# A change to a kernel

A Trainium2 kernel in Tile for eight cores. Each change is traced through the code before it is run; then its result is given, and at the end why.

## The inputs

From the reference program:

~~~python
D_MODEL = 1024
BATCH = 1
SEQ = 512
DEPTH = 2
GRID_W = 64
CTX_LEN = 256
EPS = 1e-6
N_MOD = 6
ATTN_HEADS = 8
ATTN_KV_HEADS = 2
HEAD_DIM = 64
AXIS_DIM = HEAD_DIM // 2
ROPE_THETA = 10000.0
Q_BLOCK = 128
SSM_HEADS = 8
SSM_HEAD_DIM = 64
SSM_D_INNER = SSM_HEADS * SSM_HEAD_DIM
SSM_GROUPS = 2
SSM_STATE = 64
SSM_CONV_W = 3
SSM_CHUNK = 128
SSM_CONV_DIM = SSM_D_INNER + 2 * SSM_GROUPS * SSM_STATE
Q_DIM = ATTN_HEADS * HEAD_DIM
KV_DIM = ATTN_KV_HEADS * HEAD_DIM
IDX_K = Q_DIM
IDX_V = IDX_K + KV_DIM
IDX_Z = IDX_V + KV_DIM
IDX_XBC = IDX_Z + SSM_D_INNER
IDX_DT = IDX_XBC + SSM_CONV_DIM
IN_PROJ_DIM = IDX_DT + 2 * SSM_HEADS
MIX_OUT_DIM = Q_DIM + SSM_D_INNER
SC_CONV_W = 3
FFN_HIDDEN = -(-(8 * D_MODEL) // (3 * 256)) * 256
N_EVEN = (DEPTH + 1) // 2
N_ODD = DEPTH // 2
kernel_name = "hybrid_gqa_ssd_shortconv_dit_block"
~~~

The reference program's inputs, by name, type and shape, before any split over the cores:

~~~text
x: bfloat16 [1, 512, 1024]
c: bfloat16 [1, 1024]
ctx: bfloat16 [1, 256, 1024]
c_ctx: bfloat16 [1024]
ada_w: bfloat16 [2, 1024, 6144]
ada_b: bfloat16 [2, 6144]
norm_mix: bfloat16 [2, 1024]
norm_ffn: bfloat16 [2, 1024]
ffn_w_gate: bfloat16 [2, 1024, 2816]
ffn_w_up: bfloat16 [2, 1024, 2816]
ffn_w_down: bfloat16 [2, 2816, 1024]
hy_w_in: bfloat16 [1, 1024, 2064]
hy_q_norm: bfloat16 [1, 64]
hy_k_norm: bfloat16 [1, 64]
hy_conv_w: bfloat16 [1, 3, 768]
hy_conv_b: bfloat16 [1, 768]
hy_dt_bias: bfloat16 [1, 2, 8]
hy_a_log: bfloat16 [1, 2, 8]
hy_d_skip: bfloat16 [1, 8]
hy_ssm_norm: bfloat16 [1, 512]
hy_w_out: bfloat16 [1, 1024, 1024]
sc_w_in: bfloat16 [1, 1024, 3072]
sc_conv_w: bfloat16 [1, 3, 1024]
sc_w_out: bfloat16 [1, 1024, 1024]
final_norm: bfloat16 [1024]
~~~

## The kernel

This version passes the check below. Parts that the changes do not touch are left out, as marked.

~~~python
from contextlib import ExitStack
import numpy as np
import concourse.bass as bass
from concourse import mybir
BF = mybir.dt.bfloat16
F32 = mybir.dt.float32
AF = mybir.ActivationFunctionType
OP = mybir.AluOpType
AX = mybir.AxisListType
NWARM = 8
G8 = [list(range(8))]
EPS = 1e-6
ALL = ("core_a", "core_b", "hbm")
SHARE = {
    "YOA": "wo", "YOB": "sco", "H2A": "Hl", "wgu1": "wa2", "wd1": "wa1", "scw": "W", "H3A": "H1A", "H3B": "H1B",
    "part0A": "pT", "slots0A": "wa0", "part0B": "rope", "slots0B": "sel",
    "part1A": "pT", "slots1A": "wa0", "part1B": "rope", "slots1B": "sel",
    "sgA": "rq", "sgB": "vds", "gbs": "qc1", "usA": "qg", "usB": "WG", "yoA": "qc2", "MB0": "tmp0",
    "hidA": "qsq", "hidB": "bxT", "x3A": "x0A", "x3B": "x0B",
}
def input_shard_spec():
    return {
# ... lines 23 to 33 left out
def rope_tables():
    t = np.arange(512)
    row, col = (t // 64).astype(np.float32), (t % 64).astype(np.float32)
    inv = (1.0 / (10000.0 ** (np.arange(0, 32, 2, dtype=np.float32) / np.float32(32)))).astype(np.float32)
    ang = np.concatenate([row[:, None] * inv, col[:, None] * inv], -1).astype(np.float32)
    f = (np.arange(128) % 64) // 2
    return np.concatenate([np.cos(ang).T[f], np.sin(ang).T[f]], 1).astype(np.float32)
def constants():
    i = np.arange(128)
    upper = (i[:, None] <= i[None, :]).astype(np.float32)
    lower = (i[:, None] >= i[None, :]).astype(np.float32)
    return np.concatenate([upper, lower], 1)
def row_selectors():
    sel = np.zeros((48, 15, 128), np.float32)
    for p in range(3):
        for c in range(4):
            f, b = p * 16 + c, p * 16 + 4 + c
            sel[f, 0, :] = sel[b, 1, :] = 1.0
            sel[f, 2, 0:64] = sel[b, 2, 64:128] = 1.0
            sel[p * 16 + 8 + c, 3 + c, :] = sel[p * 16 + 12 + c, 7 + c, :] = 1.0
            sel[f, 11 + c, :] = sel[b, 11 + c, :] = 1.0
    return sel.reshape(48, 1920)
def small_constants():
    i = np.arange(128)
    blk = (i[:, None] // 64 == i[None, :] // 64).astype(np.float32)
    rot = np.zeros((128, 128), np.float32)
    e = np.arange(0, 128, 2)
    rot[e + 1, e] = -1.0
    rot[e, e + 1] = 1.0
    up = i[:, None] <= i[None, :]
    lo = i[:, None] >= i[None, :]
    masks = [np.where(m, 0.0, -1e30).astype(np.float32) for m in (up, lo)]
    tok = (i[:, None] % 32 == i[None, :] % 32).astype(np.float32)
    return np.concatenate([np.eye(128, dtype=np.float32), blk, rot] + masks + [tok], 1)
class InOrder:
    def __init__(self, tc, engine):
        self.tc, self.engine, self.strict = tc, engine, True
    def __getattr__(self, name):
        method = getattr(self.engine, name)
        def call(*args, **kwargs):
            ins = method(*args, **kwargs)
            return self.tc.keep_in_program_order(ins) if self.strict else ins
        return call
def kernel(tc, ins, outs):
    nc = tc.nc
    P = nc.gpsimd
    PE, V, S = InOrder(tc, nc.tensor), InOrder(tc, nc.vector), InOrder(tc, nc.scalar)
    PE.strict = False
# ... lines 82 to 92 left out
    ):
        psa = front.enter_context(tc.psum_pool(name="psa", bufs=4))
        psb = front.enter_context(tc.psum_pool(name="psb", bufs=2))
        def T(shape, dt, name):
            return sb.tile(shape, dt, name=SHARE.get(name, name))
        def bank():
            return psa.tile([128, 512], F32, name="bank")
        def bankb():
            return psa.tile([128, 1024], BF, name="bank")
        def bank2():
            return psb.tile([128, 1024], F32, name="bank2")
        def table(name):
            S.preload_act_table_set(name)
        def warm(ps, n):
            for _ in range(n):
                tc.keep_in_program_order(PE.matmul(ps, onesb[:], warmb[:], start=True, stop=True))
        LOGEXP, SILU = "natural_log_exp_and_others", "silu_and_others"
        dma, dma2 = InOrder(tc, nc.sync).dma_start, S.dma_start
        def after(load, ins):
            tc.add_manual_dep(
                load.ins,
                ins.ins.name,
                mybir.DependencyInfo(mybir.DependencyClass.Sync, mybir.DependencyReason.DATA),
                reason="bulk load behind an exchange",
            )
        def gather(pieces, kind="repeat"):
            outs_ = [p[1] for p in pieces]
            with tc.collective(replica_groups=G8, shared_outs=outs_, sems=len(pieces)) as cc:
                for (make, o, i, pat), sem in zip(pieces, cc.sems):
                    if make is not None:
                        make()
                    inc = cc.remote_dma_broadcast_einops(o, i, remote_sem=sem, **{kind: pat})
                    cc.wait_inc(sem, inc, acquire=[o])
                return cc.last_trigger
        table(LOGEXP)
        wa0 = T([128, 2048], BF, "wa0")
        dma(out=wa0[:], in_=ins["ada_w"][0, :, 0:2048])
# ... lines 130 to 135 left out
        dma(out=xr[64:96], in_=ins["ctx"][0])
        pid = nc.sync.partition_id()
        grp = pid // 4
        dma(out=xr[0:64], in_=ins["x"][0, bass.ds(pid * 64, 64), :])
# ... lines 140 to 144 left out
        W = T([128, 8, 450], BF, "W")
        dma(out=W[:, :, 0:64], in_=wv[:, :, bass.ds(pid * 64, 64)])
        dma(out=W[:, :, 64:128], in_=wv[:, :, bass.ds(grp * 64 + 512, 64)])
        dma(out=W[:, :, 128:192], in_=wv[:, :, bass.ds(grp * 64 + 640, 64)])
# ... lines 149 to 152 left out
        P.dma_start(out=vec2[19:20, 0:64], in_=ins["hy_q_norm"][:, :])
        P.dma_start(out=vec2[19:20, 64:128], in_=ins["hy_k_norm"][:, :])
        P.dma_start(out=vec2[32:40, 64:128], in_=ins["hy_ssm_norm"][0].rearrange("(r p) -> r p", p=64))
        bs = T([128, 8], BF, "bs")
        P.dma_start(out=bs[:, 0:2], in_=ins["hy_dt_bias"][0].rearrange("a b -> (a b)").partition_broadcast(128))
        P.dma_start(out=bs[:, 2:4], in_=ins["hy_a_log"][0].rearrange("a b -> (a b)").partition_broadcast(128))
        P.dma_start(out=bs[:, 4:5], in_=ins["hy_d_skip"][0].partition_broadcast(128))
# ... lines 160 to 162 left out
        dma(out=oh[:], in_=oh_d[bass.ds(pid, 1), :].rearrange("a b -> (a b)").partition_broadcast(128))
        dma(out=W[:, :, 194:258], in_=wv[:, :, bass.ds(grp * 64 + 1792, 64)])
        dma(out=W[:, :, 258:322], in_=wv[:, :, bass.ds(pid * 64 + 1280, 64)])
        dma(out=vec2[8:11, 0:64], in_=cw[:, bass.ds(grp * 64 + 512, 64)])
        dma(out=vec2[8:11, 64:128], in_=cw[:, bass.ds(pid * 64, 64)])
        dma(out=vec2[11:12, 0:64], in_=cb[:, bass.ds(grp * 64 + 512, 64)])
        dma(out=vec2[11:12, 64:128], in_=cb[:, bass.ds(pid * 64, 64)])
        dma(out=vec2[12:15, 0:64], in_=cw[:, bass.ds(grp * 64 + 640, 64)])
        dma(out=vec2[15:16, 0:64], in_=cb[:, bass.ds(grp * 64 + 640, 64)])
        dma(out=vec2[15:16, 64:128], in_=cb[:, bass.ds(grp * 64 + 640, 64)])
        dma(out=vec2[16:19], in_=ins["sc_conv_w"][0][:, bass.ds(pid * 128, 128)])
        eyeb, blk, rotm, nfb, nbb, tokb = (csbt[:, i * 128 : i * 128 + 128] for i in range(6))
        onesb = T([128, 128], BF, "onesb")
        V.memset(onesb[:], 1.0)
        onesf = T([128, 128], F32, "onesf")
        V.memset(onesf[:], 1.0)
        warmb = T([128, 512], BF, "warmb")
        V.memset(warmb[:], 1.0)
        epst = T([128, 1], F32, "epst")
        V.memset(epst[:], EPS)
        def rsqrt(dst, src, n):
            S.activation(dst, src, AF.Ln, bias=epst[0 : dst.shape[0]], scale=1.0 / n)
            S.activation(dst, dst, AF.Exp, scale=-0.5)
        ce = T([128, 2], F32, "ce")
        S.activation(ce[:], cc2[:], AF.Exp, scale=-1.0)
        V.tensor_scalar_add(ce[:], ce[:], 1.0)
        V.reciprocal(ce[:], ce[:])
        cs = T([128, 2], BF, "cs")
        V.tensor_tensor(cs[:], cc2[:], ce[:], OP.mult)
        pa = bank()
        for j in range(16):
            PE.matmul(pa[:, 2 * j : 2 * j + 2], wa0[:, j * 128 : j * 128 + 128], cs[:], start=True, stop=True)
        ma = T([128, 32], F32, "ma")
        after(w_first, V.tensor_copy(ma[:], pa[:, 0:32]))
        junk = T([96, 1024], BF, "junk")
        ssx = T([96, 1], F32, "ssx")
        S.activation(junk[:], xr[:], AF.Square, accum_out=ssx[:])
        rsx = T([96, 1], F32, "rsx")
        rsqrt(rsx[:], ssx[:], 1024)
        dfull = T([96, 96], F32, "dfull")
        V.tensor_scalar(dfull[:], eyeb[0:96, 0:96], rsx[:], None, OP.mult)
# ... lines 204 to 208 left out
        for k in range(8):
            PE.matmul(xps[:, k * 64 : k * 64 + 64], xr[0:64, k * 128 : k * 128 + 128], eyeb[0:64, 0:64], start=True, stop=True)
        x0 = [T([128, 8, 32], F32, "x0" + "AB"[h]) for h in range(2)]
        for h in range(2):
# ... lines 213 to 217 left out
        MA = T([128, 8, 32], F32, "MA")
        gather([(None, MA[:], ma[:], "R p f -> S p R f")])
        PE.strict = True
        xn = bank2()
        xnv = xn[:].rearrange("p (k t) -> p k t", k=8)
# ... lines 223 to 230 left out
        mo = T([128, 2, 8, 2], F32, "mo")
        V.tensor_reduce(mo[:].rearrange("p m k w -> p (m k w)"), MA[:].rearrange("p r f -> p f r"), AX.X, OP.add)
        S1 = T([128, 8, 2], F32, "S1")
        B1 = T([128, 8, 2], F32, "B1")
        V.tensor_tensor(S1[:], mo[:, 1], b1[:].unsqueeze(2).to_broadcast([128, 8, 2]), OP.add)
        V.tensor_tensor(S1[:], S1[:], nmix[:, 0, :].unsqueeze(2).to_broadcast([128, 8, 2]), OP.mult)
        V.tensor_tensor(B1[:], mo[:, 0], adab[:, 0, 0, :].unsqueeze(2).to_broadcast([128, 8, 2]), OP.add)
        ho = T([128, 8, 96], BF, "ho")
        Hl = T([128, 8, 8, 64], BF, "Hl")
# ... lines 240 to 242 left out
        def h0(k0, k1, w):
            a, b, Hd = ((0, 64, Hl), (64, 96, Hc))[w]
            def f():
                n = [128, k1 - k0, b - a]
                V.tensor_tensor(tmp0[:, k0:k1, a:b], xnv[:, k0:k1, a:b], S1[:, k0:k1, w : w + 1].to_broadcast(n), OP.mult)
                h0_done.append(V.tensor_tensor(ho[:, k0:k1, a:b], tmp0[:, k0:k1, a:b], B1[:, k0:k1, w : w + 1].to_broadcast(n), OP.add))
            return f, Hd[:, k0:k1], ho[:, k0:k1, a:b], "R p k f -> S p k R f"
        trig0 = gather([h0(0, 2, 0), h0(0, 4, 1), h0(2, 4, 0), h0(4, 6, 0), h0(4, 8, 1), h0(6, 8, 0)])
        rope = T([128, 1024], F32, "rope")
        after(dma(out=rope[:, 0:512], in_=rope_d[:, 0:512]), h0_done[-1])
        dma(out=W[:, :, 322:386], in_=wv[:, :, bass.ds(grp * 64 + 1920, 64)])
        dma(out=W[:, :, 386:450], in_=wv[:, :, bass.ds(pid * 64 + 768, 64)])
        dma(out=rope[:, 512:1024], in_=rope_d[:, 512:1024])
        cstt = T([128, 256], F32, "cstt")
        dma(out=cstt[:], in_=cst_d[:])
        sel = T([48, 15, 128], BF, "sel")
        dma(out=sel[:].rearrange("p r n -> p (r n)"), in_=sel_d[:])
        wa1 = T([128, 4096], BF, "wa1")
        wa2 = T([128, 6144], BF, "wa2")
        for j in range(2):
            dma(out=wa1[:, j * 2048 : j * 2048 + 2048], in_=ins["ada_w"][0, :, 2048 + j * 2048 : 4096 + j * 2048])
        for j in range(3):
            dma(out=wa2[:, j * 2048 : j * 2048 + 2048], in_=ins["ada_w"][1, :, j * 2048 : j * 2048 + 2048])
        wo = T([128, 8, 1024], BF, "wo")
        wgu, wd = [], []
        def load_up(l):
            wgu.append(T([128, 2, 8, 352], BF, f"wgu{l}"))
            first = dma(out=wgu[l][:, 0], in_=ins["ffn_w_gate"][l].rearrange("(k p) n -> p k n", p=128))
            dma(out=wgu[l][:, 1], in_=ins["ffn_w_up"][l].rearrange("(k p) n -> p k n", p=128))
            return first
        def load_down(l):
            wd.append(T([128, 3, 1024], BF, f"wd{l}"))
            first = dma(out=wd[l][:, 0:2, :], in_=ins["ffn_w_down"][l, 0:256].rearrange("(k p) n -> p k n", p=128))
            dma(out=wd[l][0:96, 2, :], in_=ins["ffn_w_down"][l, 256:352])
            return first
        dma(out=wo[0:64], in_=ins["hy_w_out"][0, 0:512].rearrange("(r p) n -> p r n", p=64))
        dma(out=wo[64:128], in_=ins["hy_w_out"][0, 512:1024].rearrange("(r p) n -> p r n", p=64))
        load_up(0)
        upf, lof = cstt[:, 0:128], cstt[:, 128:256]
        rcos, rsin = rope[:, 0:512], rope[:, 512:1024]
        wdm = T([128, 8, 2, 8], F32, "wdm")
        V.tensor_tensor(wdm[:], wdt[:], oh[:].unsqueeze(1).unsqueeze(1).to_broadcast([128, 8, 2, 8]), OP.mult)
        wds = T([128, 8, 2], F32, "wds")
        V.tensor_reduce(wds[:], wdm[:], AX.X, OP.add)
        V.tensor_copy(W[:, :, 192:194], wds[:])
        pl = T([128, 514], BF, "pl")
# ... lines 289 to 302 left out
        vtv = vtp[:, 0:396].rearrange("p (t n) -> p t n", t=6)
        lat = lambda k: Hl[:, k].rearrange("p r f -> p (r f)")
        ctx_ = lambda k: Hc[:, k].rearrange("p r f -> p (r f)")
        def in_qk(k):
            PE.matmul(qkp[:], W[:, k, 0:128], lat(k), start=(k == 0), stop=(k == 7))
            PE.matmul(qkc, W[:, k, 0:128], ctx_(k), start=(k == 0), stop=(k == 7))
        def in_v(k):
            for i in range(6):
                tok = lat(k)[:, i * 128 : i * 128 + 128] if i < 4 else ctx_(k)[:, (i - 4) * 128 : (i - 3) * 128]
                PE.matmul(vtv[:, i, :], tok, W[:, k, 128:194], start=(k == 0 and i == 0), stop=(k == 7), skip_group_check=True)
        def in_bx(k):
            PE.matmul(bxl[:], W[:, k, 194:322], lat(k), start=(k == 0), stop=(k == 7))
            PE.matmul(bxc, W[:, k, 194:322], ctx_(k), start=(k == 0), stop=(k == 7))
        def in_cz(k):
            PE.matmul(czp[:], W[:, k, 322:450], lat(k), start=(k == 0), stop=(k == 7))
# ... lines 318 to 323 left out
            in_bx(k)
        in_v(0)
        v2 = T([128, 40], F32, "v2")
        v2p = vtp[:, 420:460]
        PE.matmul(v2p, vec2[:], eyeb[0:40, 0:40], start=False, stop=True, skip_group_check=True)
        V.tensor_copy(v2[:], v2p)
        eye = T([128, 128], F32, "eye")
        P.tensor_copy(eye[:], eyeb)
        toks = T([128, 128], F32, "toks")
        P.tensor_copy(toks[:], tokb)
        V.tensor_scalar(v2[0:64, 19:20], v2[0:64, 19:20], 0.125, None, OP.mult)
        def diags(name, np_, col, dup=1):
            t = T([np_, 3, dup, np_], BF, name)
            for j in range(3):
                for w in range(dup):
                    V.tensor_scalar(t[:, j, w, :], eyeb[0:np_, 0:np_], v2[0:np_, col + j : col + j + 1], None, OP.mult)
            return t[:].rearrange("p j w n -> p j (w n)")
        dgl = diags("dgl", 128, 8)
        dgz = diags("dgz", 64, 12, 2)
# ... lines 343 to 353 left out
        S.activation(qsq[:, 512:768], qkc, AF.Square)
        PE.matmul(nq[:, 0:512], blk, qsq[:, 0:512], start=True, stop=True)
        PE.matmul(nq[:, 512:768], blk, qsq[:, 512:768], start=True, stop=True)
        for k in range(6, 8):
            in_v(k)
# ... lines 359 to 364 left out
        rot = bank()
        PE.matmul(rot[:], rotm, qg[:, 0:512], start=True, stop=True)
        dtr = T([128, 6, 2], F32, "dtr")
        V.tensor_tensor(dtr[:], vtv[:, :, 64:66], bs[:, 0:2].unsqueeze(1).to_broadcast([128, 6, 2]), OP.add)
        dta = T([128, 6, 2], F32, "dta")
        V.scalar_tensor_tensor(dta[:], dtr[:], -1.0, dtr[:], OP.mult, OP.max)
        rq = T([128, 768], F32, "rq")
        rsqrt(rq[:], nq[:, 0:768], 64)
        S.activation(dta[:], dta[:], AF.Exp, scale=-1.0)
        S.activation(dta[:], dta[:], AF.Ln, bias=onesf[:, 0:1])
        qc2 = T([128, 512], F32, "qc2")
        V.tensor_tensor(qc2[:], rot[:], rsin, OP.mult)
        V.tensor_tensor(qc2[:], qc2[:], qc1[:], OP.add)
        dt = T([128, 6, 2], F32, "dt")
        lnd = T([128, 6, 2], F32, "lnd")
        da = T([128, 6, 2], F32, "da")
        V.scalar_tensor_tensor(dt[:], dtr[:], 0.0, dta[:], OP.max, OP.add)
        V.tensor_scalar(lnd[:], dt[:], 1e-18, None, OP.max)
        V.scalar_tensor_tensor(da[:], dt[:], -1.0, na[:].unsqueeze(1).to_broadcast([128, 6, 2]), OP.mult, OP.mult)
        V.tensor_tensor(kT[0:64, 0:512], qc2[64:128], rq[64:128, 0:512], OP.mult)
        P.tensor_tensor(kT[0:64, 512:768], qg[64:128, 512:768], rq[64:128, 512:768], OP.mult)
        V.tensor_tensor(qT[0:64, :], qc2[0:64], rq[0:64, 0:512], OP.mult)
        nm = T([128, 4], F32, "nm")
        def rowmax(i):
            sp_ = bank2()
            PE.matmul(sp_[:, 0:512], qT[0:64, i * 128 : i * 128 + 128], kT[0:64, 0:512], start=True, stop=True)
            PE.matmul(sp_[:, 512:768], qT[0:64, i * 128 : i * 128 + 128], kT[0:64, 512:768], start=True, stop=True)
            V.tensor_reduce(nm[:, i : i + 1], sp_[:, 0:768], AX.X, OP.max, negate=True)
        for k in range(4, 8):
            in_bx(k)
# ... lines 395 to 397 left out
        S.activation(lnd[:], lnd[:], AF.Ln)
        table(SILU)
        for k in range(4):
            in_cz(k)
# ... lines 402 to 404 left out
        FCH, BCH = (4, 5, 0, 1, 2), (5, 4, 3, 2, 1)
        daT = da[:].rearrange("p t d -> p d t")
        PE.matmul(cv[:, 0, :], upf, da[:, :, 0], start=True, stop=True)
        PE.matmul(cv[:, 1, :], lof, da[:, :, 1], start=True, stop=True)
        PE.matmul(cv[:, 2:4, :], onesf[:], daT, start=True, stop=True)
        rowmax(0)
        def conv(dg, src, ps, n, **kw):
            for j in range(3):
                PE.matmul(ps, dg[:, j, :], src[:, j : j + n], start=(j == 0), stop=(j == 2), **kw)
        yl = bank()
        conv(dgl, pl, yl[:], 512)
# ... lines 416 to 465 left out
        E = T([128, 2, 512], BF, "E")
        S.activation(wS[:], wS[:], AF.Exp)
        S.activation(cd2[:], cd2[:], AF.Exp)
        def decay(D, d, mk):
            PE.matmul(D[:], eyeb, mk.unsqueeze(1).to_broadcast([128, 4, 128]), start=True, stop=False)
            PE.matmul(D[:], sel[:, d, :], rA[:].rearrange("p c n -> p (c n)"), start=False, stop=False)
            PE.matmul(D[:], r48[:], sel[:, 3 + 4 * d : 7 + 4 * d, :].rearrange("p c n -> p (c n)"), start=False, stop=True)
            S.activation(E[:, d, :], D[:], AF.Exp)
        rowmax(3)
# ... lines 475 to 479 left out
        tpm = psb.tile([128, 2048], BF, name="bank2")
# ... lines 481 to 489 left out
        def keys(j):
            sp_ = bank()
            PE.matmul(sp_[:], kT[:, j * 128 : j * 128 + 128], qT[:], start=True, stop=True)
            S.activation(pT[:, j, :], sp_[:], AF.Exp)
        def values(j):
            PE.matmul(op_, vb[:, j, :], pT[:, j, :], start=(j == 0), stop=(j == 5))
# ... lines 496 to 498 left out
        R = bank()
        PE.matmul(R[:], sel[:, 2, :], rA[:].rearrange("p c n -> p (c n)"), start=True, stop=True)
        ER = T([128, 512], BF, "ER")
        S.activation(ER[:], R[:], AF.Exp)
        Wm = T([128, 512], BF, "Wm")
        P.tensor_tensor(Wm[:], E[:, 0, :], E[:, 1, :], OP.add)
        xw = T([128, 6, 2, 64], BF, "xw")
        for d in range(2):
            (P, V)[d].tensor_tensor(xw[:, :, d, :], bxT[:, :, 64:128], wS[:, d, :].unsqueeze(2).to_broadcast([128, 6, 64]), OP.mult)
        for c in range(4):
            PE.matmul(gp[:, c * 128 : c * 128 + 128], xbl[0:64, c * 128 : c * 128 + 128], C2[0:64, c * 128 : c * 128 + 128], start=True, stop=True)
        keys(2)
        keys(3)
        values(0)
        for i in range(5):
            PE.matmul(stv[0:64, i, :], bxT[:, FCH[i], 0:64], xw[:, FCH[i], 0, :], start=True, stop=True)
            PE.matmul(stv[64:128, i, :], bxT[:, BCH[i], 0:64], xw[:, BCH[i], 1, :], start=True, stop=True)
        Hs = T([128, 5, 64], F32, "Hs")
        V.tensor_copy(Hs[:, 0, :], stv[:, 0, :])
        Hb = T([128, 4, 64], BF, "Hb")
        WG = T([128, 512], BF, "WG")
        Cs = T([128, 512], BF, "Cs")
        for j in range(1, 5):
            V.scalar_tensor_tensor(Hs[:, j, :], Hs[:, j - 1, :], cd2[:, j : j + 1], stv[:, j, :], OP.mult, OP.add)
            P.tensor_copy(Hb[64:128, 4 - j, :], Hs[64:128, j, :])
            if j == 1:
# ... lines 525 to 533 left out
        yp = bank()
        PE.matmul(yp[64:128], dgk[64:128], xbl[64:128, 0:512], start=True, stop=False)
        values(4)
        values(5)
# ... lines 538 to 541 left out
            cc_ = slice(c * 128, c * 128 + 128)
            PE.matmul(yp[64:128, cc_], Hb[:, c, :], Cs[:, cc_], start=False, stop=(c == 3))
        mix = T([128, 8, 2, 32], BF, "mix")
        mixv = mix[:].rearrange("p s h i -> p (s h i)")
        V.tensor_tensor(mixv[64:128], yp[64:128], zs[64:128], OP.mult)
        rs = T([64, 512], F32, "rs")
        S.activation(rs[:], op_[64:128], AF.Ln)
        S.activation(rs[:], rs[:], AF.Exp, scale=-1.0)
        V.tensor_tensor(mixv[0:64], op_[0:64], rs[:], OP.mult)
        def ada(l, n):
            pb_ = bank()
            wt = (wa1, wa2)[l]
            for j in range(n):
                PE.matmul(pb_[:, j : j + 1], wt[:, j * 128 : j * 128 + 128], cs[:, 0:1], start=True, stop=True)
            mb = T([128, n], F32, f"mb{l}")
            S.copy(mb[:], pb_[:, 0:n])
            return mb
        def ada_gather(l, mb, n):
            MB = T([128, 8, n], F32, f"MB{l}")
            return MB, gather([(None, MB[:], mb[:], "R p f -> S p R f")])
        def ada_total(l, MB, n):
            Mv = T([128, n], F32, f"Mv{l}")
            V.tensor_reduce(Mv[:], MB[:].rearrange("p r f -> p f r"), AX.X, OP.add)
            V.tensor_tensor(Mv[:], Mv[:], vT[:, 16 + 32 * l : 16 + 32 * l + n], OP.add)
            return Mv[:].rearrange("p (m k) -> p m k", k=8)
        mb0 = ada(0, 32)
        mx = T([128, 8, 64], BF, "mx")
        mxy = T([128, 8, 64], BF, "mxy")
        mixs = mix[:].rearrange("p s h i -> p s (h i)")
        trig1 = gather(
            [
                (None, mxy[64:128], mixs[64:128], "R p S f -> S p R f"),
                (None, mx[0:64], mixs[0:64], "R p S f -> S p R f"),
            ],
            kind="rearrange",
        )
        MB0, trigm = ada_gather(0, mb0, 32)
        scw = T([128, 8, 3, 128], BF, "scw")
        scv = ins["sc_w_in"][0].rearrange("(k p) (m n) -> p k m n", p=128, m=3)
        def load_scw(m):
            return dma(out=scw[:, :, m, :], in_=scv[:, :, m, bass.ds(pid * 128, 128)])
        after(load_down(0), trigm)
        load_scw(0)
        sqm = T([128, 8, 64], BF, "sqm")
        S.activation(sqm[64:128], mxy[64:128], AF.Square)
        mxg = T([128, 8, 64], F32, "mxg")
        V.tensor_tensor(mxg[64:128], mxy[64:128], v2[64:128, 32:40].unsqueeze(2).to_broadcast([64, 8, 64]), OP.mult)
        gs = bank()
        warm(gs[:], 5)
        sqv = sqm[:].rearrange("p (g h) t -> p h g t", g=2)
        gsv = gs[64:128, 0:128].rearrange("p (g t) -> p g t", g=2)
        for h in range(4):
            PE.matmul(gsv, onesb[64:128, 0:64], sqv[64:128, h], start=(h == 0), stop=(h == 3))
        front.close()
        psc = back.enter_context(tc.psum_pool(name="psc", bufs=8))
        def bank():
            return psc.tile([128, 512], F32, name="bank")
        gr = T([128, 2, 64], F32, "gr")
        rsqrt(gr[64:128], gsv, 256)
        for g in range(2):
            V.tensor_tensor(mx[64:128, g * 4 : g * 4 + 4], mxg[64:128, g * 4 : g * 4 + 4], gr[64:128, g : g + 1, :].to_broadcast([64, 4, 64]), OP.mult)
        M0 = ada_total(0, MB0, 32)
        def scale_vec(name, sc, nrm):
            t = T([128, 8], F32, name)
            V.scalar_tensor_tensor(t[:], sc, 1.0, nrm, OP.add, OP.mult)
            return t[:]
        A0f = scale_vec("A0f", M0[:, 2, :], nffn[:, 0, :])
        bk = lambda a: a.unsqueeze(2).to_broadcast([128, 8, 32])
        def proj_res(wt, act, gate, res, name, fill):
            ps = [bank(), bank()]
            warm(ps[0][:], fill)
            xo = [T([128, 8, 32], F32, name + "AB"[h]) for h in range(2)]
            for j in range(2):
                for kf in range(4 * j, 4 * j + 4):
                    o = (kf - 4 * j) * 64
                    for r in range(8):
                        PE.matmul(ps[j][:, o : o + 64], wt[:, r, kf * 128 : kf * 128 + 128], act[:, r, :], start=(r == 0), stop=(r == 7))
                pv = ps[j][:, 0:256].rearrange("p (k h t) -> p k h t", k=4, h=2)
                jj = slice(4 * j, 4 * j + 4)
                for h in range(2):
                    V.tensor_tensor(xo[h][:, jj], pv[:, :, h], bk(gate)[:, jj], OP.mult)
                    V.tensor_tensor(xo[h][:, jj], xo[h][:, jj], res[h][:, jj], OP.add)
            return xo
        def norm_stats(xo, A, h, sp):
            xa = T([128, 8, 32], F32, "xa" + "AB"[h])
            sq_ = T([128, 8, 32], BF, "sq" + "AB"[h])
            for j in range(2):
                jj = slice(4 * j, 4 * j + 4)
                S.activation(sq_[:, jj], xo[:, jj], AF.Square)
            P.tensor_tensor(xa[:], xo[:], bk(A), OP.mult)
            def mm():
                for k in range(8):
                    PE.matmul(sp, onesb[:], sq_[:, k, :], start=(k == 0), stop=(k == 7))
            return xa, mm
        def norm_gather(xa, sp, B, h, name):
            rt = T([128, 32], F32, "rn" + "AB"[h])
            rsqrt(rt[:], sp, 1024)
            r = rt[:].unsqueeze(1).to_broadcast([128, 8, 32])
            hsb = T([128, 8, 32], BF, "hsb" + "AB"[h])
            Hn = T([128, 8, 8, 32], BF, name + "AB"[h])
            def mk(k0, k1):
                def f():
                    V.tensor_tensor(xa[:, k0:k1], xa[:, k0:k1], r[:, k0:k1], OP.mult)
                    V.tensor_tensor(hsb[:, k0:k1], xa[:, k0:k1], bk(B)[:, k0:k1], OP.add)
                return f
            t = gather([(mk(4 * j, 4 * j + 4), Hn[:, :, 4 * j : 4 * j + 4, :], hsb[:, 4 * j : 4 * j + 4, :], "R p k f -> S p R k f") for j in range(2)])
            return Hn, t
        def norm_both(x, A, B, name, fill, mid=None):
            got = []
            for h in range(2):
                sp = bank()
                xa, mm = norm_stats(x[h], A, h, sp[:, 0:32])
                if h == 1 and mid:
                    mid()
                warm(sp[:, 0:512], fill[h])
                mm()
                got.append(norm_gather(xa, sp[:, 0:32], B, h, name))
            return got
        sz = [(0, 128), (128, 256), (256, 352)]
        def ffn_up(l, Hn, h, hooks={}, fill=0):
            gb = [bank() for _ in range(3)]
            warm(gb[0][:], fill)
            for k in range(8):
                if k in hooks:
                    hooks[k]()
                for i, (a, b_) in enumerate(sz):
                    m = b_ - a
                    for w in range(2):
                        PE.matmul(gb[i][0:m, w * 256 : w * 256 + 256], wgu[l][:, w, k, a:b_], Hn[:, :, k, :], start=(k == 0 and w == 0), stop=(k == 7), skip_group_check=True)
            table(SILU)
            hid = T([128, 3, 256], BF, "hid" + "AB"[h])
            sg = T([128, 3, 256], F32, "sg" + "AB"[h])
            for i, (a, b_) in enumerate(sz):
                m = b_ - a
                S.activation(sg[0:m, i, :], gb[i][0:m, 0:256], AF.Silu)
                V.tensor_tensor(hid[0:m, i, :], gb[i][0:m, 256:512], sg[0:m, i, :], OP.mult)
            return hid
        def ffn_down(l, hid, h, gate, kfs):
            part = T([128, 4, 8, 2, 32], BF, f"part{l}" + "AB"[h])
            slots = T([128, 8, 4, 64], BF, f"slots{l}" + "AB"[h])
            def mk(j):
                def f():
                    ps = bank()
                    pss = [ps[:, 0:256], ps[:, 256:512] if j < 3 else bank()[:, 0:256]]
                    for kk in range(2):
                        kf = kfs[2 * j + kk]
                        for i, (a, b_) in enumerate(sz):
                            m = b_ - a
                            PE.matmul(pss[kk], wd[l][0:m, i, kf * 128 : kf * 128 + 128], hid[0:m, i, :], start=(i == 0), stop=(i == 2))
                    if j % 2 == 0:
                        g = gate[:, kfs[2 * j] : kfs[2 * j + 1] + 1 : kfs[2 * j + 1] - kfs[2 * j]].unsqueeze(1).unsqueeze(3).to_broadcast([128, 8, 2, 32])
                        V.tensor_tensor(part[:, j], ps[:].rearrange("p (k s f) -> p s k f", k=2, s=8), g, OP.mult)
                    else:
                        for kk in range(2):
                            kf = kfs[2 * j + kk]
                            o, i_ = part[:, j, :, kk, :], pss[kk].rearrange("p (s f) -> p s f", s=8)
                            if j == 3 and kk == 1:
                                V.tensor_scalar(o, i_, gate[:, kf : kf + 1], None, OP.mult)
                            else:
                                S.activation(o, i_, AF.Copy, scale=gate[:, kf : kf + 1])
                return f
            t = gather([(mk(j), slots[:, :, j, :], part[:, j].rearrange("p s k f -> p s (k f)"), "R p S f -> S p R f") for j in range(4)], kind="rearrange")
            table(LOGEXP)
            return slots, t
        def ffn_sum(slots, res, h, name):
            xo = T([128, 8, 32], F32, name + "AB"[h])
            for j in range(2):
                ps = bank()
                for r in range(8):
                    PE.matmul(ps[:, 0:128], eyeb, slots[:, r, 2 * j : 2 * j + 2].rearrange("p j f -> p (j f)"), start=(r == 0), stop=(r == 7))
                jj = slice(4 * j, 4 * j + 4)
                V.tensor_tensor(xo[:, jj], ps[:, 0:128].rearrange("p (k f) -> p k f", k=4), res[:, jj], OP.add)
            return xo
        x1 = proj_res(wo, mx, M0[:, 0, :], x0, "x1", 4)
        mb1 = []
        (HA, _), (HB, trig2) = norm_both(x1, A0f, M0[:, 1, :], "H1", (3, 0), lambda: mb1.append(ada(1, 48)))
        MB1, _ = ada_gather(1, mb1[0], 48)
        after(load_up(1), trig2)
        load_down(1)
        load_scw(1)
        load_scw(2)
        fnb = T([128, 256], BF, "fnb")
        for k in range(4):
            dma(out=fnb[32 * k : 32 * k + 32], in_=ins["final_norm"][k * 256 : k * 256 + 256].partition_broadcast(32))
        sco = T([128, 8, 1024], BF, "sco")
        scov = ins["sc_w_out"][0].rearrange("(k p) n -> p k n", p=128)
        def load_sco(j):
            return dma(out=sco[:, 4 * j : 4 * j + 4], in_=scov[:, 4 * j : 4 * j + 4])
        got = {}
        def sum_0a():
            x = got["x2A"] = ffn_sum(sA, x1[0], 0, "x2")
            got["sp"] = bank()
            got["xa"], got["mm"] = norm_stats(x, A1m, 0, got["sp"][:, 0:32])
        hidA = ffn_up(0, HA, 0, fill=6)
        M1 = ada_total(1, MB1, 48)
        A1m = scale_vec("A1m", M1[:, 1, :], nmix[:, 1, :])
        A1f = scale_vec("A1f", M1[:, 4, :], nffn[:, 1, :])
        natural = list(range(8))
        sA, trig = ffn_down(0, hidA, 0, M0[:, 3, :], natural)
        after(load_sco(0), trig)
        def norm_0a():
            got["mm"]()
            got["H"], _ = norm_gather(got["xa"], got["sp"][:, 0:32], M1[:, 0, :], 0, "H2")
        hidB = ffn_up(0, HB, 1, {4: sum_0a, 6: norm_0a})
        H2A = got["H"]
        sB, trig3 = ffn_down(0, hidB, 1, M0[:, 3, :], natural)
        gbs = T([128, 512], F32, "gbs")
        def sc_in(Hn, h, fill):
            reg = [bank() for _ in range(3)]
            warm(reg[2][:], fill)
            for k0 in (0, 4):
                for m in (2, 1, 0):
                    for k in range(k0, k0 + 4):
                        PE.matmul(reg[m][:, 0:256], scw[:, k, m, :], Hn[:, :, k, :], start=(k == 0), stop=(k == 7))
            half = lambda t: t.rearrange("p (s h i) -> p h s i", s=8, h=2)[:, h]
            flat = lambda t: t.rearrange("p (s i) -> p s i", s=8)
            us = T([128, 256], F32, "us" + "AB"[h])
            S.copy(us[:], reg[2][:, 0:256])
            V.tensor_tensor(half(gu[:, 1:513]), flat(reg[1][:, 0:256]), flat(us[:]), OP.mult)
            S.copy(half(gbs[:]), flat(reg[0][:, 0:256]))
        sc_in(H2A, 0, 0)
        x2B = ffn_sum(sB, x1[1], 1, "x2")
        sp = bank()
        xa, mm = norm_stats(x2B, A1m, 1, sp[:, 0:32])
        warm(sp[:], 3)
        mm()
        H2B, trigh = norm_gather(xa, sp[:, 0:32], M1[:, 0, :], 1, "H2")
        after(load_sco(1), trigh)
        sc_in(H2B, 1, 8)
        yb = T([128, 8, 2, 32], BF, "yb")
        ybv = yb[:].rearrange("p s h i -> p (s h i)")
        for j in range(2):
            cp = bank()
            c = slice(256 * j, 256 * j + 256)
            conv(dgs, gu[:, 256 * j : 256 * j + 258], cp[:, 0:256], 256)
            V.tensor_tensor(ybv[:, c], gbs[:, c], cp[:, 0:256], OP.mult)
        my = T([128, 8, 64], BF, "my")
        gather([(None, my[:], yb[:].rearrange("p s h i -> p s (h i)"), "R p S f -> S p R f")], kind="rearrange")
        x3 = proj_res(sco, my, M1[:, 2, :], [got["x2A"], x2B], "x3", 6)
        (HA, _), (HB, _) = norm_both(x3, A1f, M1[:, 3, :], "H3", (3, 3))
        def final_sum(h):
            x3p = T([128, 2, 4, 32], F32, "x3p" + "AB"[h])
            P.tensor_copy(x3p[:].rearrange("p q k t -> p k q t"), x3[h][:].rearrange("p (k q) t -> p k q t", q=2))
            xf = [bank(), bank()]
            ssp = bank()
            ss = T([128, 2], F32, "ss" + "AB"[h])
            sqj = T([128, 128], BF, "sqj" + "AB"[h])
            def residual():
                for q in range(2):
                    PE.matmul(xf[q][:, 0:128], x3p[:, q].rearrange("p k t -> p (k t)"), eye[:], start=True, stop=False)
            def total(slots):
                for q in range(2):
                    for r in range(8):
                        PE.matmul(xf[q][:, 0:128], slots[:, r, 2 * q : 2 * q + 2].rearrange("p j f -> p (j f)"), eyeb, start=False, stop=(r == 7))
                    S.activation(sqj[:], xf[q][:, 0:128], AF.Square, accum_out=ss[:, q : q + 1])
            def finish():
                for q in range(2):
                    PE.matmul(ssp[:, 0:1], toks[:], ss[:, q : q + 1], start=(q == 0), stop=(q == 1))
                r4 = T([128, 1], F32, "r4" + "AB"[h])
                rsqrt(r4[:], ssp[:, 0:1], 1024)
                yo = T([128, 256], BF, "yo" + "AB"[h])
                YO = T([128, 8, 256], BF, "YO" + "AB"[h])
                def mk():
                    for q in range(2):
                        c = slice(q * 128, q * 128 + 128)
                        V.scalar_tensor_tensor(yo[:, c], xf[q][:, 0:128], r4[:], fnb[:, c], OP.mult, OP.mult)
                gather([(mk, YO[0:64], yo[0:64], "R p f -> S p R f"), (None, YO[64:128], yo[64:128], "R p f -> S p R f")])
                ov = out[0].rearrange("(r h t) (k c) -> h k t r c", h=2, t=32, c=256)[h]
                for k in range(4):
                    dma(out=ov[k], in_=YO[32 * k : 32 * k + 32])
            return residual, total, finish
        interleaved = [4 * (j % 2) + j // 2 + 2 * kk for j in range(4) for kk in range(2)]
        hidA = ffn_up(1, HA, 0, fill=3)
        sA, _ = ffn_down(1, hidA, 0, M1[:, 5, :], interleaved)
        fa = final_sum(0)
        hidB = ffn_up(1, HB, 1, {3: fa[0], 4: lambda: fa[1](sA), 6: fa[2]})
        sB, _ = ffn_down(1, hidB, 1, M1[:, 5, :], interleaved)
        residual, total, finish = final_sum(1)
        residual()
        total(sB)
        finish()
~~~

## The check

Each version is built for the chip and then run in the instruction-level simulator with its race detector on. The run must end, and the outputs must be finite and agree with the reference within bounds. A version can fail by a data race, a semaphore race, a deadlock, NaN or inf, wrong values, a read of memory that it has not written, or a refusal by the build. The simulator fills memory that was never written with NaN and refuses most reads of bytes that still belong to an earlier tile. Tile gives a tile its slot at its first write; tiles of one tag take their slots in the order in which the code first writes them, while other ready work may be reordered; a deadlock over slots is found when the kernel is built.

## Change 1, to the kernel above

~~~diff
--- before.py
+++ after.py
@@ -176,6 +176,10 @@
         V.memset(onesb[:], 1.0)
         onesf = T([128, 128], F32, "onesf")
         V.memset(onesf[:], 1.0)
+        mean = T([128, 128], BF, "mean")
+        V.memset(mean[:], 1.0 / 1024)
+        gmean = T([128, 64], BF, "gmean")
+        V.memset(gmean[:], 1.0 / 256)
         warmb = T([128, 512], BF, "warmb")
         V.memset(warmb[:], 1.0)
         epst = T([128, 1], F32, "epst")
@@ -183,6 +187,8 @@
         def rsqrt(dst, src, n):
             S.activation(dst, src, AF.Ln, bias=epst[0 : dst.shape[0]], scale=1.0 / n)
             S.activation(dst, dst, AF.Exp, scale=-0.5)
+        def rsqrt_mean(dst, src):
+            P.tensor_scalar(dst, src, EPS, -0.5, OP.add, OP.pow)
         ce = T([128, 2], F32, "ce")
         S.activation(ce[:], cc2[:], AF.Exp, scale=-1.0)
         V.tensor_scalar_add(ce[:], ce[:], 1.0)
@@ -267,9 +273,10 @@
         wgu, wd = [], []
         def load_up(l):
             wgu.append(T([128, 2, 8, 352], BF, f"wgu{l}"))
-            first = dma(out=wgu[l][:, 0], in_=ins["ffn_w_gate"][l].rearrange("(k p) n -> p k n", p=128))
-            dma(out=wgu[l][:, 1], in_=ins["ffn_w_up"][l].rearrange("(k p) n -> p k n", p=128))
-            return first
+            load_gate(l, 0)
+            load_gate(l, 1)
+        def load_gate(l, w):
+            return dma(out=wgu[l][:, w], in_=ins[("ffn_w_gate", "ffn_w_up")[w]][l].rearrange("(k p) n -> p k n", p=128))
         def load_down(l):
             wd.append(T([128, 3, 1024], BF, f"wd{l}"))
             first = dma(out=wd[l][:, 0:2, :], in_=ins["ffn_w_down"][l, 0:256].rearrange("(k p) n -> p k n", p=128))
@@ -330,7 +337,7 @@
         eye = T([128, 128], F32, "eye")
         P.tensor_copy(eye[:], eyeb)
         toks = T([128, 128], F32, "toks")
-        P.tensor_copy(toks[:], tokb)
+        P.tensor_scalar(toks[:], tokb, 1.0 / 1024, None, OP.mult)
         V.tensor_scalar(v2[0:64, 19:20], v2[0:64, 19:20], 0.125, None, OP.mult)
         def diags(name, np_, col, dup=1):
             t = T([np_, 3, dup, np_], BF, name)
@@ -548,6 +555,7 @@
         S.activation(rs[:], op_[64:128], AF.Ln)
         S.activation(rs[:], rs[:], AF.Exp, scale=-1.0)
         V.tensor_tensor(mixv[0:64], op_[0:64], rs[:], OP.mult)
+        table(SILU)
         def ada(l, n):
             pb_ = bank()
             wt = (wa1, wa2)[l]
@@ -591,13 +599,13 @@
         sqv = sqm[:].rearrange("p (g h) t -> p h g t", g=2)
         gsv = gs[64:128, 0:128].rearrange("p (g t) -> p g t", g=2)
         for h in range(4):
-            PE.matmul(gsv, onesb[64:128, 0:64], sqv[64:128, h], start=(h == 0), stop=(h == 3))
+            PE.matmul(gsv, gmean[64:128], sqv[64:128, h], start=(h == 0), stop=(h == 3))
         front.close()
         psc = back.enter_context(tc.psum_pool(name="psc", bufs=8))
         def bank():
             return psc.tile([128, 512], F32, name="bank")
         gr = T([128, 2, 64], F32, "gr")
-        rsqrt(gr[64:128], gsv, 256)
+        rsqrt_mean(gr[64:128], gsv)
         for g in range(2):
             V.tensor_tensor(mx[64:128, g * 4 : g * 4 + 4], mxg[64:128, g * 4 : g * 4 + 4], gr[64:128, g : g + 1, :].to_broadcast([64, 4, 64]), OP.mult)
         M0 = ada_total(0, MB0, 32)
@@ -631,11 +639,11 @@
             P.tensor_tensor(xa[:], xo[:], bk(A), OP.mult)
             def mm():
                 for k in range(8):
-                    PE.matmul(sp, onesb[:], sq_[:, k, :], start=(k == 0), stop=(k == 7))
+                    PE.matmul(sp, mean[:], sq_[:, k, :], start=(k == 0), stop=(k == 7))
             return xa, mm
         def norm_gather(xa, sp, B, h, name):
             rt = T([128, 32], F32, "rn" + "AB"[h])
-            rsqrt(rt[:], sp, 1024)
+            rsqrt_mean(rt[:], sp)
             r = rt[:].unsqueeze(1).to_broadcast([128, 8, 32])
             hsb = T([128, 8, 32], BF, "hsb" + "AB"[h])
             Hn = T([128, 8, 8, 32], BF, name + "AB"[h])
@@ -661,33 +669,52 @@
         def ffn_up(l, Hn, h, hooks={}, fill=0):
             gb = [bank() for _ in range(3)]
             warm(gb[0][:], fill)
-            for k in range(8):
-                if k in hooks:
-                    hooks[k]()
-                for i, (a, b_) in enumerate(sz):
-                    m = b_ - a
-                    for w in range(2):
-                        PE.matmul(gb[i][0:m, w * 256 : w * 256 + 256], wgu[l][:, w, k, a:b_], Hn[:, :, k, :], start=(k == 0 and w == 0), stop=(k == 7), skip_group_check=True)
-            table(SILU)
             hid = T([128, 3, 256], BF, "hid" + "AB"[h])
             sg = T([128, 3, 256], F32, "sg" + "AB"[h])
-            for i, (a, b_) in enumerate(sz):
-                m = b_ - a
-                S.activation(sg[0:m, i, :], gb[i][0:m, 0:256], AF.Silu)
-                V.tensor_tensor(hid[0:m, i, :], gb[i][0:m, 256:512], sg[0:m, i, :], OP.mult)
+            def mm(k, i):
+                a, b_ = sz[i]
+                for w in range(2):
+                    PE.matmul(gb[i][0 : b_ - a, w * 256 : w * 256 + 256], wgu[l][:, w, k, a:b_], Hn[:, :, k, :], start=(k == 0 and w == 0), stop=(k == 7), skip_group_check=True)
+            for step in range(7):
+                if step in hooks:
+                    hooks[step]()
+                if step < 4:
+                    for i in range(3):
+                        mm(step, i)
+                else:
+                    i = step - 4
+                    for k in range(4, 8):
+                        mm(k, i)
+                    m = sz[i][1] - sz[i][0]
+                    S.activation(sg[0:m, i, :], gb[i][0:m, 0:256], AF.Silu)
+                    V.tensor_tensor(hid[0:m, i, :], gb[i][0:m, 256:512], sg[0:m, i, :], OP.mult)
             return hid
         def ffn_down(l, hid, h, gate, kfs):
             part = T([128, 4, 8, 2, 32], BF, f"part{l}" + "AB"[h])
             slots = T([128, 8, 4, 64], BF, f"slots{l}" + "AB"[h])
+            early = {}
+            def mm(j, kk, i):
+                kf, m = kfs[2 * j + kk], sz[i][1] - sz[i][0]
+                first = i == 0 and (kk == 0 or j == 3)
+                PE.matmul(early[j][1][kk], wd[l][0:m, i, kf * 128 : kf * 128 + 128], hid[0:m, i, :], start=first, stop=(i == 2), skip_group_check=True)
+            def open_(j):
+                ps = bank()
+                early[j] = ps, [ps[:, 0:256], ps[:, 256:512] if j < 3 else bank()[:, 0:256]]
             def mk(j):
                 def f():
-                    ps = bank()
-                    pss = [ps[:, 0:256], ps[:, 256:512] if j < 3 else bank()[:, 0:256]]
+                    if j == 0:
+                        open_(0)
+                        open_(1)
+                        for i in range(2):
+                            for jj in range(2):
+                                for kk in range(2):
+                                    mm(jj, kk, i)
+                    if j > 1:
+                        open_(j)
                     for kk in range(2):
-                        kf = kfs[2 * j + kk]
-                        for i, (a, b_) in enumerate(sz):
-                            m = b_ - a
-                            PE.matmul(pss[kk], wd[l][0:m, i, kf * 128 : kf * 128 + 128], hid[0:m, i, :], start=(i == 0), stop=(i == 2))
+                        for i in range(2 if j < 2 else 0, 3):
+                            mm(j, kk, i)
+                    ps, pss = early[j]
                     if j % 2 == 0:
                         g = gate[:, kfs[2 * j] : kfs[2 * j + 1] + 1 : kfs[2 * j + 1] - kfs[2 * j]].unsqueeze(1).unsqueeze(3).to_broadcast([128, 8, 2, 32])
                         V.tensor_tensor(part[:, j], ps[:].rearrange("p (k s f) -> p s k f", k=2, s=8), g, OP.mult)
@@ -701,7 +728,6 @@
                                 S.activation(o, i_, AF.Copy, scale=gate[:, kf : kf + 1])
                 return f
             t = gather([(mk(j), slots[:, :, j, :], part[:, j].rearrange("p s k f -> p s (k f)"), "R p S f -> S p R f") for j in range(4)], kind="rearrange")
-            table(LOGEXP)
             return slots, t
         def ffn_sum(slots, res, h, name):
             xo = T([128, 8, 32], F32, name + "AB"[h])
@@ -715,11 +741,11 @@
         x1 = proj_res(wo, mx, M0[:, 0, :], x0, "x1", 4)
         mb1 = []
         (HA, _), (HB, trig2) = norm_both(x1, A0f, M0[:, 1, :], "H1", (3, 0), lambda: mb1.append(ada(1, 48)))
-        MB1, _ = ada_gather(1, mb1[0], 48)
-        after(load_up(1), trig2)
-        load_down(1)
-        load_scw(1)
+        MB1, trig2 = ada_gather(1, mb1[0], 48)
+        after(load_scw(1), trig2)
         load_scw(2)
+        wgu.append(T([128, 2, 8, 352], BF, "wgu1"))
+        load_gate(1, 0)
         fnb = T([128, 256], BF, "fnb")
         for k in range(4):
             dma(out=fnb[32 * k : 32 * k + 32], in_=ins["final_norm"][k * 256 : k * 256 + 256].partition_broadcast(32))
@@ -741,10 +767,11 @@
         after(load_sco(0), trig)
         def norm_0a():
             got["mm"]()
-            got["H"], _ = norm_gather(got["xa"], got["sp"][:, 0:32], M1[:, 0, :], 0, "H2")
-        hidB = ffn_up(0, HB, 1, {4: sum_0a, 6: norm_0a})
+            got["H"], got["t"] = norm_gather(got["xa"], got["sp"][:, 0:32], M1[:, 0, :], 0, "H2")
+        hidB = ffn_up(0, HB, 1, {4: sum_0a, 5: norm_0a})
         H2A = got["H"]
         sB, trig3 = ffn_down(0, hidB, 1, M0[:, 3, :], natural)
+        after(load_sco(1), trig3)
         gbs = T([128, 512], F32, "gbs")
         def sc_in(Hn, h, fill):
             reg = [bank() for _ in range(3)]
@@ -766,7 +793,7 @@
         warm(sp[:], 3)
         mm()
         H2B, trigh = norm_gather(xa, sp[:, 0:32], M1[:, 0, :], 1, "H2")
-        after(load_sco(1), trigh)
+        after(load_gate(1, 1), trigh)
         sc_in(H2B, 1, 8)
         yb = T([128, 8, 2, 32], BF, "yb")
         ybv = yb[:].rearrange("p s h i -> p (s h i)")
@@ -776,7 +803,8 @@
             conv(dgs, gu[:, 256 * j : 256 * j + 258], cp[:, 0:256], 256)
             V.tensor_tensor(ybv[:, c], gbs[:, c], cp[:, 0:256], OP.mult)
         my = T([128, 8, 64], BF, "my")
-        gather([(None, my[:], yb[:].rearrange("p s h i -> p s (h i)"), "R p S f -> S p R f")], kind="rearrange")
+        trigy = gather([(None, my[:], yb[:].rearrange("p s h i -> p s (h i)"), "R p S f -> S p R f")], kind="rearrange")
+        after(load_down(1), trigy)
         x3 = proj_res(sco, my, M1[:, 2, :], [got["x2A"], x2B], "x3", 6)
         (HA, _), (HB, _) = norm_both(x3, A1f, M1[:, 3, :], "H3", (3, 3))
         def final_sum(h):
@@ -798,7 +826,7 @@
                 for q in range(2):
                     PE.matmul(ssp[:, 0:1], toks[:], ss[:, q : q + 1], start=(q == 0), stop=(q == 1))
                 r4 = T([128, 1], F32, "r4" + "AB"[h])
-                rsqrt(r4[:], ssp[:, 0:1], 1024)
+                rsqrt_mean(r4[:], ssp[:, 0:1])
                 yo = T([128, 256], BF, "yo" + "AB"[h])
                 YO = T([128, 8, 256], BF, "YO" + "AB"[h])
                 def mk():
@@ -814,7 +842,7 @@
         hidA = ffn_up(1, HA, 0, fill=3)
         sA, _ = ffn_down(1, hidA, 0, M1[:, 5, :], interleaved)
         fa = final_sum(0)
-        hidB = ffn_up(1, HB, 1, {3: fa[0], 4: lambda: fa[1](sA), 6: fa[2]})
+        hidB = ffn_up(1, HB, 1, {3: fa[0], 4: lambda: fa[1](sA), 5: fa[2]})
         sB, _ = ffn_down(1, hidB, 1, M1[:, 5, :], interleaved)
         residual, total, finish = final_sum(1)
         residual()
~~~

### Trace

1. Hunks in order.
 - Hunk 1 adds SBUF tiles `mean` [128,128] BF (256 B per partition) and `gmean` [128,64] BF (128 B), each filled by `V.memset`.
 - Hunk 2 adds `rsqrt_mean`, one `P.tensor_scalar` with add then pow.
 - Hunk 3 splits `load_up` into two `load_gate` calls, and the return value goes.
 - Hunk 4 scales `toks` by 1/1024 on `P`.
 - Hunk 5 adds `table(SILU)` after the `rs` activations.
 - Hunk 6 makes the group-norm matmul use `gmean`, and `gr` comes from `rsqrt_mean(gr[64:128], gsv)`.
 - Hunk 7 makes `norm_stats` use `mean`, and `norm_gather` calls `rsqrt_mean(rt[:], sp)`.
 - Hunk 8 reorders `ffn_up` into seven steps, drops its table load, and opens `ffn_down` groups 0 and 1 early on tag `bank`.
 - Hunk 9 drops `table(LOGEXP)` in `ffn_down`.
 - Hunks 10, 11, 12 and 13 move the loads of `scw`, `wgu1`, `sco` and `wd1`, and move the hook `norm_0a` from 6 to 5.
 - Hunk 14 makes `r4` come from `rsqrt_mean(r4[:], ssp[:, 0:1])`.
 - Hunk 15 moves the `fa[2]` hook from 6 to 5.

2. Hunk 1. `mean` and `gmean` are written whole by `V.memset` before any matmul reads them. 1/1024 and 1/256 are powers of two, so BF holds them exactly. Growth is 384 bytes per partition. Some allocation lines are left out, so no total can be formed. `onesb` remains in use by `warm`. Closed for the values.

3. Hunk 2. The operands of `P.tensor_scalar(dst, src, EPS, -0.5, OP.add, OP.pow)` need placing. `P = nc.gpsimd` is printed in `kernel`, and `P` is not one of the `InOrder` wrappers. The arithmetic is (src + EPS)^-0.5, which matches the old form once src is already a mean: Ln with scale 1/n and bias EPS, then Exp with scale -0.5. The question is in which memory `src` lies at each of the three call sites. That is taken in steps 5, 6 and 9.

4. Hunks 3 to 5.
 - `load_gate` is bound in the enclosing scope before `load_up(0)` is called, so the closure resolves. `load_up(0)` is called as a bare statement, so its None return is unused, and the old `after(load_up(1), trig2)` is removed.
 - `toks` on `P`: `tokb` is a slice of `csbt`, whose allocation is in left-out lines. The old line `P.tensor_copy(toks[:], tokb)` reads the same operand on the same engine, so the operand's memory does not change. The multiplier is an immediate.
 - `table(SILU)` follows the two `rs` activations, which use Ln and Exp. Is any Ln or Exp printed after it? The callers of `rsqrt` after this point were `gr`, `rt` and `r4`, and all three now call `rsqrt_mean`. What remains on `S` is Square, Silu, Copy and plain copies. The Trainium skill's page "ScalarE: Activation LUTs" says cheap functions fill every set; it does not name Square among those it lists. This one stays unproved, and nothing printed contradicts it.

5. Hunk 6. `gs = bank()` is written while `bank` is still `psa.tile([128, 512], F32, name="bank")`, with `psa` from `tc.psum_pool`. `gsv = gs[64:128, 0:128].rearrange(...)` is therefore a view of PSUM. The matmul `PE.matmul(gsv, gmean[64:128], sqv[64:128, h], ...)` contracts 64 partitions into 64 output partitions. `gmean[64:128]` is [64,64], the same shape as the old `onesb[64:128, 0:64]`, so the matmul is sound. Next comes `rsqrt_mean(gr[64:128], gsv)`, whose body is `P.tensor_scalar(dst, src, ...)` with `src = gsv`. That is a GpSimd instruction whose input is PSUM. Under "PSUM — Partial Sum Buffer" the Trainium skill says GpSimd has no PSUM port at all, and that any GpSimd operation with a PSUM operand fails the back end's verifier. Is there a copy to SBUF in between? The lines from the `gsv` definition to the call are the four matmuls, `front.close()`, the `psc` pool, the new `bank` and `gr`; none copies `gsv`. The old `rsqrt` read the same view through `S.activation`, and ScalarE may read PSUM. The change of engine is what makes the operand illegal.

6. Hunk 7. In `norm_both`, `sp = bank()` now comes from `psc`, again a PSUM pool, and `norm_gather(xa, sp[:, 0:32], ...)` passes it to `rsqrt_mean(rt[:], sp)`. This is GpSimd reading PSUM again, for h = 0 and h = 1 at H1, for both H2 calls and for both at H3. The `mm` loop is otherwise sound: eight matmuls with `mean[:]`, start at k = 0, stop at k = 7, sum x² times 1/1024. On the `P` queue the neighbouring `P.tensor_tensor(xa[:], xo[:], bk(A), OP.mult)` has `xo` in SBUF, and `A` is an SBUF vector. Only the new instruction carries a PSUM operand.

7. Hunk 8, `ffn_up`.
 - Steps 0 to 3 run `mm(step, i)` for three i. Step 4 runs k = 4..7 for i = 0, step 5 for i = 1, step 6 for i = 2. Each bank gets k = 0..7 once.
 - Start fires at k = 0, w = 0 and clears the bits of the whole bank. The w = 1 matmul at k = 0 finds clear bits in columns 256 to 511 and overwrites.
 - `warm` on `gb[0]` comes before that start, and its writes are discarded by it.
 - Banks: three `gb`, plus in the hooks two from `ffn_sum` and one `sp`, so six of eight. At step 5 `norm_0a` opens none.

8. Hunk 8, `ffn_down`.
 - For j = 0, `open_(0)` and `open_(1)` take two banks. The loop runs i = 0: (0,0) start, (0,1) no start, (1,0) start, (1,1) no start; then i = 1 for the four.
 - At j = 0 the finish loop has `range(2, 3)`, so i = 2 with stop. At j = 1 it is the same. At j = 2 the range is 0..2: kk = 0 starts, and kk = 1 begins with clear bits in its own columns, which it overwrites.
 - At j = 3 `open_` takes two banks and both start. The hid slices i = 0, 1 and 2 are each written in `ffn_up` before.
 - At most five banks are opened in one call, and each is drained by `part`. This closes.

9. Hunks 9 to 15.
 - `wgu1` (tag `wa2`) is first written by `load_gate(1, 0)`, after `ada(1, 48)` has read `wa2`. `wd1` (tag `wa1`) is written after `trigy`, well past `ada(0, 32)`. `load_gate(1, 1)` and `load_down(1)` both stand before `ffn_up(1, ...)`, and `wgu[1]` and `wd[1]` exist by list order.
 - `sco` halves are loaded before `proj_res(sco, ...)`.
 - For H2, `got["mm"]` is set in the step 4 hook and read in the step 5 hook. `fa[1](sA)` at 4 precedes `fa[2]` at 5.
 - In `finish`, `ssp = bank()` is PSUM, and `rsqrt_mean(r4[:], ssp[:, 0:1])` is the third call of the same kind. Scaling `toks` by 1/1024 gives the right mean.

10. Weighing. The reordering of the FFN, the moved loads and the constants hold in the printed lines. The decisive fault is that `P.tensor_scalar` in `rsqrt_mean` takes a PSUM input at every call, first at `rsqrt_mean(gr[64:128], gsv)`. It does not depend on any schedule and stands in straight code that is always emitted. It is met while the kernel is built, ahead of anything at run time, so the unproved table-set point in step 4 does not come into play. The forecast is a refusal by the build for a GpSimd instruction with a PSUM operand.

Verdict before the run: the build refuses it (chance of passing: 4 in 100).

### Result

The version was refused by the build.

~~~text
AssertionError: tensor_scalar on nc.gpsimd: op0=add and op1=pow must each be one of bypass, add, subtract, mult, max, min, is_equal, is_gt, is_ge, is_le, is_lt, the Pool engine's TENSOR_SCALAR op set (neuron-cc: NCC_IXCG966 "Instruction engine check failed (Pool)"; a bit-vector op pair is a Vector-engine-only form there, NCC_IBIR766). not_equal and the bit-vector ops run on nc.vector.tensor_scalar; divide, pow, mod and abs_max on neither engine's tensor_scalar
~~~

## Trying a fix

The message refuses op1=pow in tensor_scalar on nc.gpsimd: pow is outside the listed Pool op set, and neither engine's tensor_scalar takes it. The only printed line with that pair is the body of rsqrt_mean, P.tensor_scalar(dst, src, EPS, -0.5, OP.add, OP.pow), added by change 1. Steps 5, 6 and 9 named that line for another reason: gsv, sp and ssp are PSUM operands, which GpSimd cannot read. A move to V would cure only that. The repair can supply (src + EPS)^-0.5 from legal operations on an engine that reads PSUM. ScalarE's Ln and Exp do both; with src already a mean, the count is 1. Since the change leaves SILU resident, LOGEXP is loaded before the pair and SILU restored after. One body mends all three call sites.

~~~diff
--- before.py
+++ after.py
@@ -189,5 +189,7 @@
             S.activation(dst, dst, AF.Exp, scale=-0.5)
         def rsqrt_mean(dst, src):
-            P.tensor_scalar(dst, src, EPS, -0.5, OP.add, OP.pow)
+            table(LOGEXP)
+            rsqrt(dst, src, 1)
+            table(SILU)
         ce = T([128, 2], F32, "ce")
         S.activation(ce[:], cc2[:], AF.Exp, scale=-1.0)
~~~

rsqrt(dst, src, 1) adds EPS through epst and yields exp(-0.5 ln(mean + EPS)) in the form that passed before, so both the pow operator and the GpSimd reads of PSUM are gone. The mean matrices, scaled toks, reordered FFN and moved loads stay. The remaining risk lies in what the refusal hid: 384 further bytes per partition, early bank groups and moved loads. The traced bank counts stay within eight, so a pass is favoured. Chance of passing: 80 in 100.

The patched version passed the check.

The run confirms that the Ln and Exp form builds and that nothing the refusal had hidden fails this check; the patched version was not run on a chip. The patch cures the fault. It gives up part of the change: these roots are back on ScalarE, and each call of `rsqrt_mean` loads LOGEXP and then SILU. No run tested the regrouped FFN or the moved loads alone, so neither is proven singly.

## Why change 1 failed

The deciding rule comes from the message: a Pool `tensor_scalar` may carry only the ops of its own set, and `pow` is not among them. The instruction is emitted first at `rsqrt_mean(gr[64:128], gsv)`. The other new Pool `tensor_scalar`, on `toks`, uses `OP.mult` alone and is legal by the same list.

The PSUM operand that the trace found breaks a separate rule. The message does not mention it, and no run shows what the build would say of it with a legal op. The old kernel was safe on both counts because `rsqrt` ran on ScalarE.

On a chip. The build refuses this version, so no program exists and nothing reaches a chip.

The trace in hindsight. The outcome was reached by a wrong cause: steps 5, 6, 9 and 10 rest on the PSUM operand, which is a real fault but not the one reported. Step 3 stopped at "The arithmetic is (src + EPS)^-0.5" and never tested whether Pool's `tensor_scalar` takes `pow`. Step 10's "The decisive fault is that `P.tensor_scalar` in `rsqrt_mean` takes a PSUM input" is false: the build stopped at the op pair. The patched version has no such operand either, since ScalarE reads the bank. Step 8's "At most five banks are opened in one call" holds: two, one, two. The doubt of step 4 about Square is settled for the check only, as the patched version restores SILU after each root and passes. Step 4's comparison with the old Pool copy of `tokb` holds. Step 9 misplaces one line: `ssp = bank()` stands in the body of `final_sum`, and `finish` only uses it.

To carry over. When a computation moves to GpSimd, check each op against the set that instruction accepts on that engine, and check separately that no operand is a PSUM view.
